# A change to a kernel

A Trainium2 kernel in Tile for eight cores. Each change is traced through the code before it is run; then its result is given, and at the end why.

## The inputs

From the reference program:

~~~python
D_MODEL = 1024
BATCH = 1
SEQ = 512
DEPTH = 2
N_MEM = 256
GROUP_WIDTH = 512
D_MIX = 4 * GROUP_WIDTH
NORM_EPS = 1e-6
RET_HEADS = 4
RET_HEAD_DIM = 128
RET_CHUNK = 128
ROPE_BASE = 10000.0
SSD_HEADS = 8
SSD_HEAD_DIM = 64
SSD_GROUPS = 2
SSD_STATE = 128
SSD_CONV = 4
SSD_CHUNK = 128
SSD_BC = SSD_GROUPS * SSD_STATE
SSD_CONV_DIM = GROUP_WIDTH + 2 * SSD_BC
SSD_NORM_GROUP = GROUP_WIDTH // SSD_GROUPS
DT_MIN = 1e-3
DT_MAX = 1e-1
A_INIT_MIN = 1.0
A_INIT_MAX = 16.0
SB_HEADS = 4
SB_HEAD_DIM = 128
SB_BLOCK = 128
MEM_HEADS = 4
MEM_HEAD_DIM = 128
IN_SIZES = (GROUP_WIDTH, GROUP_WIDTH, GROUP_WIDTH, GROUP_WIDTH,
            SSD_CONV_DIM, GROUP_WIDTH, SSD_HEADS,
            GROUP_WIDTH, GROUP_WIDTH, GROUP_WIDTH, GROUP_WIDTH,
            GROUP_WIDTH, GROUP_WIDTH)
D_IN = sum(IN_SIZES)
kernel_name = 'hymba_style_ret_ssd_stickbreak_mem'
_drawn_inputs = setup_float32
def setup_float32(seed: int = 0) -> dict:
    key = jax.random.key(0)
    ks = jax.random.split(key, 14)
    f32 = jnp.float32
    def gain(k, shape):
        return 1.0 + 0.02 * jax.random.normal(k, shape, f32)
    dt0 = jnp.exp(jax.random.uniform(ks[7], (DEPTH, SSD_HEADS), f32, math.log(DT_MIN), math.log(DT_MAX)))
    return {
        'x': jax.random.normal(ks[0], (BATCH, SEQ, D_MODEL), f32),
        'mem': jax.random.normal(ks[1], (BATCH, N_MEM, D_MODEL), f32),
        'pre_norm_g': gain(ks[2], (DEPTH, D_MODEL)),
        'post_norm_g': gain(ks[3], (DEPTH, D_MODEL)),
        'w_in': jax.random.normal(ks[4], (DEPTH, D_MODEL, D_IN), f32) * D_MODEL ** -0.5,
        'conv_w': jax.random.normal(ks[5], (DEPTH, SSD_CONV, SSD_CONV_DIM), f32) * SSD_CONV ** -0.5,
        'conv_b': 0.02 * jax.random.normal(ks[6], (DEPTH, SSD_CONV_DIM), f32),
        'dt_bias': dt0 + jnp.log(-jnp.expm1(-dt0)),
        'a_log': jnp.log(jax.random.uniform(ks[8], (DEPTH, SSD_HEADS), f32, A_INIT_MIN, A_INIT_MAX)),
        'd_skip': gain(ks[9], (DEPTH, SSD_HEADS)),
        'ssd_norm_g': gain(ks[10], (DEPTH, GROUP_WIDTH)),
        'mem_norm_g': gain(ks[11], (DEPTH, D_MODEL)),
        'w_mem_kv': jax.random.normal(ks[12], (DEPTH, D_MODEL, 2 * GROUP_WIDTH), f32) * D_MODEL ** -0.5,
        'w_out': jax.random.normal(ks[13], (DEPTH, D_MIX, D_MODEL), f32) * D_MIX ** -0.5,
    }
def setup_float32(seed=0):
    import zlib
    import numpy as np
    out = dict(_drawn_inputs(seed))
    spreads = {}
    factors = {'post_norm_g': 2.747, 'd_skip': 5.026, 'ssd_norm_g': 3.499, 'mem_norm_g': 8.0}
    for name, (base, spread) in spreads.items():
        noise = np.random.default_rng([zlib.crc32(name.encode()), seed]).standard_normal(out[name].shape)
        drawn = base * np.exp(spread * noise) if base else spread * noise
        out[name] = jnp.asarray(drawn.astype(out[name].dtype))
    for name, factor in factors.items():
        out[name] = (out[name] * factor).astype(out[name].dtype)
    return out
def setup_inputs():
    return {k: jnp.asarray(v).astype(jnp.bfloat16) for k, v in setup_float32(0).items()}
~~~

## The kernel

This version passes the check below. Lines that stand in the diff are not repeated here, as marked.

~~~python
import numpy as np
import ml_dtypes
import concourse.bass as bass
from concourse import mybir
from contextlib import ExitStack
F32 = mybir.dt.float32
BF = mybir.dt.bfloat16
ACT = mybir.ActivationFunctionType
ALU = mybir.AluOpType
AX = mybir.AxisListType
ENG = mybir.EngineType
GROUPS = [list(range(8))]
NEG = -1.0e30
EPS = 1e-6
SCALE = 128 ** -0.5
OFS = [0, 512, 896, 1152]
def input_shard_spec():
    return {"x": (None, ("core_a", "core_b"), None)}
def _tables():
    bf = ml_dtypes.bfloat16
    d = 128
    inv = 10000.0 ** (-np.arange(0, d, 2, dtype=np.float64) / d)
    t = np.arange(512, dtype=np.float64)
    ang = t[:, None] * inv[None, :]
    cos = np.concatenate([np.cos(ang), np.cos(ang)], 1).T
    sin = np.concatenate([np.sin(ang), np.sin(ang)], 1).T
    g = 1.0 - 2.0 ** (-5.0 - np.arange(4))
    tab = np.zeros((4, 128, 4, 512))
    for h in range(4):
        dk = g[h] ** (256 - t) * SCALE
        dq = g[h] ** (t - 256)
        tab[h, :, 0], tab[h, :, 1] = cos * dk, sin * dk
        tab[h, :, 2], tab[h, :, 3] = cos * dq, sin * dq
    p = np.arange(128)
    rot = np.zeros((128, 128))
    rot[p[64:], p[64:] - 64] = -1.0
    rot[p[:64], p[:64] + 64] = 1.0
    k_, m_ = p[:, None], p[None, :]
    consts = np.stack([
        np.eye(128),
        rot,
        np.where(k_ > m_, -1.0, 0.0),
        -np.ones((128, 128)),
        np.full((128, 128), 1.0 / 128),
        np.where(k_ <= m_, 0.0, NEG),
        np.ones((128, 128)),
        np.where(k_ < m_, 0.0, NEG),
        np.where(k_ <= m_, 1.0, 0.0),
    ], 1)
    cf = np.stack([np.eye(128), np.where(k_ <= m_, 1.0, 0.0), np.ones((128, 128))], 1)
    pc = np.zeros((8, 2))
    pc[:4] = (1.0, 1.0 / 128)
    pc[4:] = (SCALE, 0.0)
    return tab.astype(bf), consts.astype(bf), cf.astype(np.float32), pc.astype(np.float32)
def kernel(tc, ins, outs):
    nc = tc.nc
    V, S, G, PE = nc.vector, nc.scalar, nc.gpsimd, nc.tensor
    out = outs[0]
    pid = nc.partition_id()
    half = pid % 2
    pair = pid // 2
    grp = pid // 4
    hd = pid % 4
    tab_n, consts_n, cf_n, pc_n = _tables()
    tab_d = nc.inline_tensor(tab_n, "ropetab")
    consts_d = nc.inline_tensor(consts_n, "constsb")
    cf_d = nc.inline_tensor(cf_n, "constsf")
    pc_d = nc.inline_tensor(pc_n, "percore")
    es = ExitStack()
    cp = es.enter_context(tc.sbuf_pool(name="const", bufs=1))
    wp = es.enter_context(tc.sbuf_pool(name="wts", bufs=1))
    ap = es.enter_context(tc.sbuf_pool(name="act", bufs=1))
    pj = es.enter_context(tc.psum_pool(name="pj", bufs=3))
    ps = es.enter_context(tc.psum_pool(name="ps", bufs=5))
    def pjt(shape, dt=F32):
        return pj.tile(shape, dt, tag="pj", name="pj")
    def pst(shape, dt=F32):
        return ps.tile(shape, dt, tag="ps", name="ps")
    def st(shape, dt, tag, bufs=1):
        return ap.tile(shape, dt, tag=tag, name=tag, bufs=bufs)
    def mm(o, l, r, start=True, stop=True):
        PE.matmul(o, l, r, start=start, stop=stop, skip_group_check=True)
    def act(o, i, f, **kw):
        return S.activation(o, i, f, **kw)
    flight = []
    def dma(o, i, depth=3):
        d = nc.sync.dma_start(out=o, in_=i)
        if len(flight) >= depth:
            tc.add_manual_dep(d.ins, flight[-depth].ins.name,
                              mybir.DependencyInfo(mybir.DependencyClass.Sync, mybir.DependencyReason.DATA),
                              reason="bounded prefetch")
        flight.append(d)
# ... lines 93 to 100 stand in the diff
    vec = cp.tile([64, 128], BF, name="vec")
    nc.sync.dma_start(out=vec[0:16, :], in_=ins["pre_norm_g"].rearrange("l (k p) -> (l k) p", p=128))
    nc.scalar.dma_start(out=vec[16:32, :], in_=ins["mem_norm_g"].rearrange("l (k p) -> (l k) p", p=128))
    nc.sync.dma_start(out=vec[32:40, :], in_=ins["ssd_norm_g"].rearrange("l (k p) -> (l k) p", p=128))
    for q in range(2):
# ... lines 106 to 112 stand in the diff
        w["out"] = [wp.tile([128, 4, 512], BF, name=f"w_o{i}{l}") for i in range(4)]
        W.append(w)
# ... lines 115 to 138 stand in the diff
    for i, nm in enumerate(("dt_bias", "a_log", "d_skip")):
# ... lines 140 to 166 stand in the diff
    dconv = cp.tile([128, 2, 4, 128], BF, name="dconv")
# ... lines 168 to 190 stand in the diff
        tp = pst([128, 4, 128], BF)
        for j in range(4):
            PE.transpose(tp[:, j, :], hn[:, j * 128:(j + 1) * 128], ident)
# ... lines 194 to 226 stand in the diff
            act(st([128, 1024], BF, "mb", 2)[:], memn[:, b, :], ACT.Square, accum_out=ss[:, b:b + 1])
            for q in range(2):
                tp = pst([128, 4, 128], BF)
                for j in range(4):
                    PE.transpose(tp[:, j, :], memn[:, b, (q * 4 + j) * 128:(q * 4 + j + 1) * 128], ident)
                V.tensor_copy(memT[:, q * 4:(q + 1) * 4, b * 128:(b + 1) * 128], tp[:])
        rsqrt(rmem[:], ss[:], 1.0 / 1024)
        dr = st([128, 2, 128], F32, "dr")
        for b in range(2):
            V.tensor_scalar(dr[:, b, :], identf, rmem[:, b:b + 1], None, ALU.mult)
        rp = pst([128, 2, 128])
        mm(rp[:], onesf, dr[:])
        V.tensor_copy(rbc[:], rp[:])
    def mem_kv(l):
        mg = st([128, 8, 256], BF, "mg")
        V.tensor_tensor(mg[:], memT[:], vt[:, 16 + l * 8:24 + l * 8].unsqueeze(2).to_broadcast([128, 8, 256]), ALU.mult)
# ... lines 243 to 264 stand in the diff
                            vt[:, 32 + l * 4 + t:33 + l * 4 + t], None, ALU.mult)
    def layer(l, hT):
# ... lines 267 to 518 stand in the diff
        V.scalar_tensor_tensor(u[:], u[:], r[:], ssx[:], ALU.mult, ALU.add)
# ... lines 520 to 532 stand in the diff
~~~

## The check

Each version is built for the chip and then run in the instruction-level simulator with its race detector on. The run must end, and the outputs must be finite and agree with the reference within bounds. A version can fail by a data race, a semaphore race, a deadlock, NaN or inf, wrong values, a read of memory that it has not written, or a refusal by the build. The simulator fills memory that was never written with NaN and refuses most reads of bytes that still belong to an earlier tile. Tile gives a tile its slot at its first write; tiles of one tag take their slots in the order in which the code first writes them, while other ready work may be reordered; a deadlock over slots is found when the kernel is built.

## Change 1, to the kernel above

~~~diff
--- before.py
+++ after.py
@@ -93,8 +93,6 @@
         return d
     xf = cp.tile([128, 1024], BF, name="xf")
     nc.sync.dma_start(out=xf[:], in_=ins["x"][0])
-    xb = cp.tile([128, 512], BF, name="xb")
-    nc.scalar.dma_start(out=xb[:], in_=ins["x"][0][:, bass.ds(half * 512, 512)])
     cb = cp.tile([128, 9, 128], BF, name="cb")
     nc.scalar.dma_start(out=cb[:], in_=consts_d[:, :, :])
     ident, rot, ntri, nones, o128, cmask, ones, smask, kmask = (cb[:, i, :] for i in range(9))
@@ -106,7 +104,7 @@
         sl = bass.ds(pid * 64 + q * 512, 64)
         nc.sync.dma_start(out=vec[40:48, q * 64:(q + 1) * 64], in_=ins["conv_w"].rearrange("l k c -> (l k) c")[:, sl])
         nc.scalar.dma_start(out=vec[48:50, q * 64:(q + 1) * 64], in_=ins["conv_b"][:, sl])
-    WID = dict(u=128, g=128, z=64, gm=128, v=136, k=128, q=128, qm=128, mkv=256)
+    WID = dict(z=72, u=128, g=128, gm=128, k=128, q=128, qm=128, v=128, mkv=256)
     W = []
     for l in range(2):
         w = {nm: wp.tile([128, 8, wd], BF, name=f"w_{nm}{l}") for nm, wd in WID.items()}
@@ -115,24 +113,26 @@
     hcol = grp * 3592 + hd * 128
     def ld(dst, l, col, n):
         dma(dst, ins["w_in"][l][:, bass.ds(col, n)].rearrange("(k p) c -> p k c", p=128))
+    def load_zu(l):
+        w = W[l]
+        ld(w["z"][:, :, 0:64], l, pid * 64 + 3072, 64)
+        dma(w["z"][:, :, 64:72], ins["w_in"][l][:, 3584:3592].rearrange("(k p) c -> p k c", p=128))
+        ld(w["u"][:, :, 0:64], l, pid * 64 + 2048, 64)
+        ld(w["u"][:, :, 64:128], l, pid * 64 + 2560, 64)
     def load_in(l):
         w = W[l]
-        ld(w["u"][:, :, 0:64], l, pid * 64 + 2048, 64)
-        ld(w["u"][:, :, 64:128], l, pid * 64 + 2560, 64)
-        ld(w["v"][:, :, 0:128], l, hcol + 1024, 128)
-        dma(w["v"][:, :, 128:136], ins["w_in"][l][:, 3584:3592].rearrange("(k p) c -> p k c", p=128))
         ld(w["g"][:], l, hcol + 1536, 128)
-        ld(w["z"][:], l, pid * 64 + 3072, 64)
         ld(w["gm"][:], l, pair * 128 + 6152, 128)
-        ld(w["qm"][:], l, pair * 128 + 5640, 128)
         ld(w["k"][:], l, hcol + 512, 128)
         ld(w["q"][:], l, hcol, 128)
+        ld(w["qm"][:], l, pair * 128 + 5640, 128)
+        ld(w["v"][:], l, hcol + 1024, 128)
     def load_mkv(l):
         for q in range(2):
             dma(W[l]["mkv"][:, :, q * 128:(q + 1) * 128],
                 ins["w_mem_kv"][l][:, bass.ds(pair * 128 + q * 512, 128)].rearrange("(k p) c -> p k c", p=128))
     def load_out(l):
-        for q in range(4):
+        for q in (0, 2, 3, 1):
             dma(W[l]["out"][q][:],
                 ins["w_out"][l][q * 512:(q + 1) * 512, bass.ds(half * 512, 512)].rearrange("(t p) c -> p t c", p=128))
     scal = cp.tile([128, 3, 16], BF, name="scal")
@@ -140,27 +140,27 @@
         nc.scalar.dma_start(out=scal[:, i, :], in_=ins[nm].rearrange("l h -> (l h)").partition_broadcast(128))
     pc = cp.tile([128, 2], F32, name="pc")
     nc.scalar.dma_start(out=pc[:], in_=pc_d[bass.ds(pid, 1), :].rearrange("a c -> (a c)").partition_broadcast(128))
-    load_in(0)
+    memn = cp.tile([128, 2, 1024], BF, name="memn")
     cf = cp.tile([128, 3, 128], F32, name="cf")
+    tab = cp.tile([128, 4, 512], BF, name="tab")
+    pg = cp.tile([128, 2, 512], BF, name="pg")
+    load_zu(0)
     dma(cf[:], cf_d[:, :, :])
-    identf, cumf, onesf = (cf[:, i, :] for i in range(3))
-    tab = cp.tile([128, 4, 512], BF, name="tab")
-    dma(tab[:], tab_d[bass.ds(hd, 1), :, :, :].rearrange("a p c t -> (a p) c t"))
-    memn = cp.tile([128, 2, 1024], BF, name="memn")
     dma(memn[:], ins["mem"][0].rearrange("(b p) d -> p b d", p=128))
     load_mkv(0)
-    pg = cp.tile([128, 2, 512], BF, name="pg")
+    load_in(0)
+    dma(tab[:], tab_d[bass.ds(hd, 1), :, :, :].rearrange("a p c t -> (a p) c t"))
     for l in range(2):
         dma(pg[:, l, :], ins["post_norm_g"][l, bass.ds(half * 512, 512)].partition_broadcast(128))
     load_out(0)
+    load_mkv(1)
+    load_zu(1)
     load_in(1)
-    load_mkv(1)
     load_out(1)
-    S.preload_act_table_set("natural_log_exp_and_others")
+    identf, cumf, onesf = (cf[:, i, :] for i in range(3))
     epst = cp.tile([128, 1], F32, name="epst")
-    V.memset(epst[:], EPS)
     c30 = cp.tile([128, 1], F32, name="c30")
-    V.memset(c30[:], 30.0)
+    ssx = cp.tile([128, 1], F32, name="ssx")
     xs = cp.tile([128, 512], F32, name="xs")
     vt = cp.tile([128, 50], F32, name="vt")
     pgk = cp.tile([128, 2, 4], F32, name="pgk")
@@ -168,23 +168,28 @@
     sc = cp.tile([128, 3, 2], F32, name="sc")
     nega = cp.tile([128, 2], F32, name="nega")
     dsk = cp.tile([64, 2, 64], BF, name="dsk")
+    memT = cp.tile([128, 8, 256], BF, name="memT")
+    rmem = cp.tile([128, 2], F32, name="rmem")
+    rbc = cp.tile([128, 2, 128], F32, name="rbc")
+    kmT = [cp.tile([128, 2, 256], BF, name=f"kmT{l}") for l in range(2)]
+    vm = [cp.tile([128, 2, 128], BF, name=f"vm{l}") for l in range(2)]
     def rsqrt(o, i, scale, n=128):
         t = st([128] + list(o.shape[1:]), F32, "rst%d" % o.free_size(), 2)
         act(t[0:n], i, ACT.Ln, scale=scale, bias=epst[0:n, :])
         act(o, t[0:n], ACT.Exp, scale=-0.5)
+    def exchange(dsts, srcs, **kw):
+        with tc.collective(replica_groups=GROUPS, shared_outs=[d[:] for d in dsts], sems=len(dsts)) as cc:
+            ns = [cc.remote_dma_broadcast_einops(d[:], s, remote_sem=rs, **kw) for d, s, rs in zip(dsts, srcs, cc.sems)]
+            for d, n, rs in zip(dsts, ns, cc.sems):
+                cc.wait_inc(rs, n, acquire=[d[:]])
+        return dsts
     def gather(dst, src, pat):
-        with tc.collective(replica_groups=GROUPS, shared_outs=[dst[:]], sems=1) as cc:
-            (rs,) = cc.sems
-            n = cc.remote_dma_broadcast_einops(dst[:], src, remote_sem=rs, repeat=pat)
-            cc.wait_inc(rs, n, acquire=[dst[:]])
-        return dst
-    def a2a(src, shape, pat, tag):
-        dst = st(shape, BF, tag)
-        with tc.collective(replica_groups=GROUPS, shared_outs=[dst[:]], sems=1) as cc:
-            (rs,) = cc.sems
-            n = cc.remote_dma_broadcast_einops(dst[:], src, remote_sem=rs, rearrange=pat)
-            cc.wait_inc(rs, n, acquire=[dst[:]])
-        return dst
+        return exchange([dst], [src], repeat=pat)[0]
+    def warm(n):
+        p = pst([128, 512])
+        for _ in range(n):
+            mm(p[:], ident, cbf[:, 0:512])
+    cbf = cb[:].rearrange("p a b -> p (a b)")
     def send_hidden(l, r1):
         hn = st([128, 512], BF, "hn", 2)
         V.tensor_scalar(hn[:], xs[:], r1[:], None, ALU.mult)
@@ -194,33 +199,30 @@
         mine = st([128, 4, 128], BF, "mine", 2)
         V.tensor_tensor(mine[:], tp[:], pgk[:, l, :].unsqueeze(2).to_broadcast([128, 4, 128]), ALU.mult)
         return gather(st([128, 8, 4, 128], BF, "hT"), mine[:], "R p j r -> S p R j r")
-    def setup_scalars():
+    def setup():
+        S.preload_act_table_set("natural_log_exp_and_others")
+        V.memset(epst[:], EPS)
+        V.memset(c30[:], 30.0)
+        r1 = st([128, 1], F32, "r1", 2)
+        act(st([128, 1024], BF, "mb", 2)[:], xf[:], ACT.Square, accum_out=ssx[:])
+        rsqrt(r1[:], ssx[:], 1.0 / 1024)
+        V.tensor_copy(xs[:], xf[:, bass.ds(half * 512, 512)])
+        vps = pst([128, 64], BF)
+        PE.transpose(vps[:, 0:50], vec[0:50, :], ident[0:50, 0:50])
+        V.tensor_copy(vt[:], vps[:, 0:50])
+        for l in range(2):
+            V.tensor_copy(pgk[:, l, :], vt[:, bass.ds(half * 4 + l * 8, 4)])
+        return r1
+    def setup2():
         for l in range(2):
             V.tensor_copy(sc[:, :, l:l + 1], scal[:, :, bass.ds(pid + l * 8, 1)])
         act(nega[:], sc[:, 1, :], ACT.Exp)
         V.tensor_scalar(nega[:], nega[:], -1.0, None, ALU.mult)
         for l in range(2):
             V.tensor_scalar(dsk[:, l, :], ident[0:64, 0:64], sc[0:64, 2, l:l + 1], None, ALU.mult)
-    ssx = cp.tile([128, 1], F32, name="ssx")
-    r1 = st([128, 1], F32, "r1", 2)
-    act(st([128, 1024], BF, "mb", 2)[:], xf[:], ACT.Square, accum_out=ssx[:])
-    rsqrt(r1[:], ssx[:], 1.0 / 1024)
-    V.tensor_copy(xs[:], xb[:])
-    vps = pst([128, 64], BF)
-    PE.transpose(vps[:, 0:50], vec[0:50, :], ident[0:50, 0:50])
-    V.tensor_copy(vt[:], vps[:, 0:50])
-    for l in range(2):
-        V.tensor_copy(pgk[:, l, :], vt[:, bass.ds(half * 4 + l * 8, 4)])
-    hT = send_hidden(0, r1)
-    setup_scalars()
-    for l in range(2):
-        for k in range(4):
-            V.tensor_scalar(dconv[:, l, k, :], ident, vt[:, 40 + l * 4 + k:41 + l * 4 + k], None, ALU.mult)
-    memT = cp.tile([128, 8, 256], BF, name="memT")
-    rmem = cp.tile([128, 2], F32, name="rmem")
-    rbc = cp.tile([128, 2, 128], F32, name="rbc")
-    kmT = [cp.tile([128, 2, 256], BF, name=f"kmT{l}") for l in range(2)]
-    vm = [cp.tile([128, 2, 128], BF, name=f"vm{l}") for l in range(2)]
+        for l in range(2):
+            for k in range(4):
+                V.tensor_scalar(dconv[:, l, k, :], ident, vt[:, 40 + l * 4 + k:41 + l * 4 + k], None, ALU.mult)
     def mem_prep():
         ss = st([128, 2], F32, "mss")
         for b in range(2):
@@ -243,22 +245,24 @@
         kp = pjt([128, 256])
         for k in range(8):
             mm(kp[:], W[l]["mkv"][:, k, 0:128], mg[:, k, :], k == 0, k == 7)
+        vp = pjt([128, 2, 128])
+        for b in range(2):
+            for k in range(8):
+                mm(vp[:, b, :], mg[:, k, b * 128:(b + 1) * 128], W[l]["mkv"][:, k, 128:256], k == 0, k == 7)
+        return kp, vp
+    def mem_kv_finish(l, kp, vp):
         kf = st([128, 256], F32, "kf")
         V.tensor_tensor(kf[:], kp[:], rbc[:].rearrange("p b m -> p (b m)"), ALU.mult)
         V.tensor_copy(kmT[l][:, 0, :], kf[:])
         V.tensor_tensor(kmT[l][:, 1, :], kf[:], kmT[l][:, 0, :], ALU.subtract)
-        vp = pjt([128, 2, 128])
-        for b in range(2):
-            for k in range(8):
-                mm(vp[:, b, :], mg[:, k, b * 128:(b + 1) * 128], W[l]["mkv"][:, k, 128:256], k == 0, k == 7)
         for b in range(2):
             V.tensor_scalar(vm[l][:, b, :], vp[:, b, :], rmem[:, b:b + 1], None, ALU.mult)
     def prep_weights(l):
         wv = W[l]["v"]
         s = st([128, 8], F32, "wvs")
-        V.tensor_reduce(s[:], wv[:, :, 0:128], AX.X, ALU.add)
+        V.tensor_reduce(s[:], wv[:], AX.X, ALU.add)
         V.tensor_scalar(s[:], s[:], pc[:, 1:2], None, ALU.mult)
-        V.tensor_tensor(wv[:, :, 0:128], wv[:, :, 0:128], s[:].unsqueeze(2).to_broadcast([128, 8, 128]), ALU.subtract)
+        V.tensor_tensor(wv[:], wv[:], s[:].unsqueeze(2).to_broadcast([128, 8, 128]), ALU.subtract)
     def scale_wout(l):
         for t in range(4):
             V.tensor_scalar(W[l]["out"][1][:, t, :], W[l]["out"][1][:, t, :],
@@ -267,252 +271,317 @@
         w = W[l]
         kt = [(e, j) for e in range(2) for j in range(4)]
         hq = st([128, 8, 4, 64], BF, "hq")
-        for q in range(2):
-            V.tensor_copy(hq[:, q * 4:(q + 1) * 4, :, :].rearrange("p r j f -> p (r j) f"),
-                          hT[:, q * 4:(q + 1) * 4, :, bass.ds(half * 64, 64)].rearrange("p r j f -> p (r j) f"))
-        def proj(nm, m, own=False):
+        def proj(nm, m, own=False, ks=range(8), p=None):
             n = 256 if own else 512
-            p = pjt([128, n])
+            p = p or pjt([128, n])
             src = hq if own else hT
-            for k, (e, j) in enumerate(kt):
-                mm(p[0:m, :], w[nm][:, k, :], src[:, e::2, j, :], k == 0, k == 7)
+            for k in ks:
+                e, j = kt[k]
+                mm(p[0:m, :], w[nm][:, k, 0:m], src[:, e::2, j, :], k == 0, k == 7)
             return p
+        pz = proj("z", 72, p=pst([128, 512]))
+        dtT = st([72, 512], F32, "dtT")
+        V.tensor_copy(dtT[64:72, :], pz[64:72, :])
+        pu = proj("u", 128)
+        dps = pst([128, 4, 8])
+        for i in range(4):
+            mm(dps[:, i, :], dtT[64:72, i * 128:(i + 1) * 128], identf[64:72, 64:72])
+        dtr = st([128, 4, 1], F32, "dtr")
+        V.tensor_scalar(dtr[:], dps[:, :, bass.ds(pid, 1)], sc[:, 0, l:l + 1], None, ALU.add)
+        dtr = dtr[:].rearrange("p a b -> p (a b)")
+        dl = st([128, 4], F32, "dl")
+        V.tensor_scalar(dl[:], dtr, 30.0, None, ALU.min)
+        act(dl[:], dl[:], ACT.Exp)
+        act(dl[:], dl[:], ACT.Ln, bias=1.0)
         S.preload_act_table_set("silu_and_others")
-        p = proj("u", 128)
         xr = st([128, 515], BF, "xr")
         V.memset(xr[:, 0:3], 0.0)
-        V.tensor_copy(xr[:, 3:515], p[:])
-        prep_weights(l)
-        vv = st([128, 4, 128], BF, "vv")
-        dtr = st([128, 4], F32, "dtr")
-        def values(i):
-            p = pjt([128, 136])
-            for k, (e, j) in enumerate(kt):
-                mm(p[:], hT[:, 2 * i + e, j, :], w["v"][:, k, :], k == 0, k == 7)
-            V.tensor_scalar(dtr[:, i:i + 1], p[:, bass.ds(pid + 128, 1)], sc[:, 0, l:l + 1], None, ALU.add)
-            V.tensor_copy(vv[:, i, :], p[:, 0:128])
-        values(0)
+        V.tensor_copy(xr[:, 3:515], pu[:])
+        gp = proj("g", 128, ks=range(4))
+        V.tensor_tensor(dl[:], dl[:], dtr, ALU.max)
+        da = st([128, 4], F32, "da")
+        V.tensor_scalar(da[:], dl[:], nega[:, l:l + 1], None, ALU.mult)
         cps = pst([128, 512])
         for k in range(4):
             mm(cps[:], dconv[:, l, k, :], xr[:, k:k + 512], k == 0, k == 3)
-        xc = st([128, 512], BF, "xc")
-        act(xc[:], cps[:], ACT.Silu, bias=vt[:, 48 + l:49 + l])
-        bcg = gather(st([64, 8, 512], BF, "bcg"), xc[64:128, :], "R p f -> S p R f")
-        for i in range(1, 4):
-            values(i)
-        gp = proj("g", 128)
-        gate = st([128, 512], BF, "gate")
-        act(gate[:], gp[:], ACT.Silu)
-        pz = proj("z", 64)
-        zs = st([64, 512], BF, "zs")
-        act(zs[:], pz[0:64, :], ACT.Silu)
-        pm = proj("gm", 128, True)
-        gm = st([128, 256], BF, "gm")
-        act(gm[:], pm[:], ACT.Silu)
-        S.preload_act_table_set("natural_log_exp_and_others")
-        dl = st([128, 4], F32, "dl")
-        V.tensor_scalar(dl[:], dtr[:], 30.0, None, ALU.min)
-        act(dl[:], dl[:], ACT.Exp)
-        act(dl[:], dl[:], ACT.Ln, bias=1.0)
-        V.tensor_tensor(dl[:], dl[:], dtr[:], ALU.max)
-        da = st([128, 4], F32, "da")
-        V.tensor_scalar(da[:], dl[:], nega[:, l:l + 1], None, ALU.mult)
-        qmp = proj("qm", 128, True)
-        qmT = st([128, 2, 256], BF, "qmT")
-        V.tensor_scalar(qmT[:, 0, :], qmp[:], SCALE, None, ALU.mult)
-        V.scalar_tensor_tensor(qmT[:, 1, :], qmp[:], SCALE, qmT[:, 0, :], ALU.mult, ALU.subtract)
         ac = pst([128, 4])
         mm(ac[:], cumf, da[:], True, False)
         for i in range(3):
             mm(ac[:, i + 1:4], onesf, da[:, i:i + 1].to_broadcast([128, 3 - i]), False, i == 2)
+        proj("g", 128, ks=range(4, 8), p=gp)
+        xc = st([128, 512], BF, "xc")
+        act(xc[:], cps[:], ACT.Silu, bias=vt[:, 48 + l:49 + l])
+        bcg = gather(st([64, 8, 512], BF, "bcg"), xc[64:128, :], "R p f -> S p R f")
         am = st([128, 2, 4], F32, "am")
         V.tensor_copy(am[:, 0, :], ac[:])
         V.tensor_scalar(am[:, 1, :], ac[:], -1.0, None, ALU.mult)
         dg = st([128, 4, 128], F32, "dg")
         for i in range(4):
             V.tensor_scalar(dg[:, i, :], identf, am[:, 0, i:i + 1], None, ALU.mult)
+        for q in range(2):
+            V.tensor_copy(hq[:, q * 4:(q + 1) * 4, :, :].rearrange("p r j f -> p (r j) f"),
+                          hT[:, q * 4:(q + 1) * 4, :, bass.ds(half * 64, 64)].rearrange("p r j f -> p (r j) f"))
+        zs = st([64, 512], BF, "zs")
+        act(zs[:], pz[0:64, :], ACT.Silu)
+        gate = st([128, 512], BF, "gate")
+        act(gate[:], gp[:], ACT.Silu)
         xtp = pst([128, 4, 64], BF)
         for i in range(4):
             PE.transpose(xtp[:, i, :], xc[0:64, i * 128:(i + 1) * 128], ident[0:64, 0:64])
         xdt = st([128, 4, 64], BF, "xdt")
         V.tensor_tensor(xdt[:], xtp[:], dl[:].unsqueeze(2).to_broadcast([128, 4, 64]), ALU.mult)
+        pm = proj("gm", 128, True)
+        gm = st([128, 256], BF, "gm")
+        act(gm[:], pm[:], ACT.Silu)
+        S.preload_act_table_set("natural_log_exp_and_others")
+        abc = pst([128, 512])
+        mm(abc[:], onesf, dg[:].rearrange("p i n -> p (i n)"))
+        dm = st([128, 4, 128], F32, "dm")
+        V.tensor_tensor(dm[:], abc[:].rearrange("p (i n) -> p i n", i=4), cmask.unsqueeze(1).to_broadcast([128, 4, 128]), ALU.add)
+        kp = proj("k", 128)
+        L = st([128, 1280], BF, "L")
+        for j in range(4):
+            act(L[:, OFS[j]:OFS[j] + 128], dm[:, j, :], ACT.Exp, bias=am[:, 1, j:j + 1])
+            if j < 3:
+                act(L[:, OFS[j] + 128:OFS[j] + 512 - 128 * j], abc[:, (j + 1) * 128:512], ACT.Exp, bias=am[:, 1, j:j + 1])
+        kT = st([128, 512], BF, "kT")
+        act(kT[:], kp[:], ACT.Copy)
         bc = st([128, 2, 512], BF, "bc")
         for q in range(2):
             for e in range(2):
                 V.tensor_copy(bc[e * 64:(e + 1) * 64, q, :], bcg[:, bass.ds(grp * 2 + (q * 4 + e), 1), :].rearrange("p a f -> p (a f)"))
-        kp = proj("k", 128)
-        kT = st([128, 512], BF, "kT")
-        act(kT[:], kp[:], ACT.Copy)
-        abc, abm = pst([128, 512]), pst([128, 512])
-        dgf = dg[:].rearrange("p i n -> p (i n)")
-        mm(abm[:], onesf, dgf, True, False)
-        for i in range(4):
-            mm(abm[:, i * 128:(i + 1) * 128], ident, cmask, False, i == 3)
-        mm(abc[:], onesf, dgf)
-        qp = proj("q", 128)
-        qT = st([128, 512], BF, "qT")
-        V.tensor_scalar(qT[:], qp[:], pc[:, 0:1], None, ALU.mult)
-        o = st([128, 4, 2, 128], BF, "o")
-        om = st([128, 4, 2, 64], BF, "om")
-        oss = st([64, 4, 2, 128], BF, "oss")
-        L = st([128, 1280], BF, "L")
-        def ssd():
-            M = st([128, 1280], BF, "M")
+        if l == 0:
+            mem_kv_finish(0, *mem_kv(0))
+            prep_weights(0)
+        M = st([128, 1280], BF, "M")
+        for j in range(4):
+            wd = 512 - 128 * j
+            cbp = pjt([128, 512])
+            mm(cbp[:, 0:wd], bc[:, 0, j * 128:(j + 1) * 128], bc[:, 1, j * 128:512])
+            V.tensor_tensor(M[:, OFS[j]:OFS[j] + wd], cbp[:, 0:wd], L[:, OFS[j]:OFS[j] + wd], ALU.mult)
+        oa = st([128, 4, 2, 256], BF, "oa")
+        vv = st([128, 4, 128], BF, "vv")
+        qmT = st([128, 2, 256], BF, "qmT")
+        pe_ = st([128, 2, 256], BF, "pe_")
+        pT = st([128, 2, 256], BF, "pT")
+        sm = st([128, 2], F32, "sm")
+        mx = st([128, 2], F32, "mx")
+        def ssd_pe():
             yss = pst([64, 512])
             mm(yss[:], dsk[:, l, :], xc[0:64, :], True, False)
             for j in range(4):
-                wd = 512 - 128 * j
-                act(L[:, OFS[j]:OFS[j] + 128], abm[:, j * 128:(j + 1) * 128], ACT.Exp, bias=am[:, 1, j:j + 1])
-                if j < 3:
-                    act(L[:, OFS[j] + 128:OFS[j] + 512 - 128 * j], abc[:, (j + 1) * 128:512], ACT.Exp, bias=am[:, 1, j:j + 1])
-                cbp = pjt([128, 512])
-                mm(cbp[:, 0:wd], bc[:, 0, j * 128:(j + 1) * 128], bc[:, 1, j * 128:512])
-                V.tensor_tensor(M[:, OFS[j]:OFS[j] + wd], cbp[:, 0:wd], L[:, OFS[j]:OFS[j] + wd], ALU.mult)
-                mm(yss[:, j * 128:512], xdt[:, j, :], M[:, OFS[j]:OFS[j] + wd], False, j == 3)
-            V.tensor_tensor(oss[:, :, 0, :], yss[:].rearrange("p (a f) -> p a f", a=4), zs[:].rearrange("p (a f) -> p a f", a=4), ALU.mult)
-            V.tensor_copy(oss[:, :, 1, :], oss[:, :, 0, :])
-        def memory():
+                mm(yss[:, j * 128:512], xdt[:, j, :], M[:, OFS[j]:OFS[j] + 512 - 128 * j], False, j == 3)
+            return yss
+        def ssd_gate(yss):
+            y4, z4 = yss[:].rearrange("p (a f) -> p a f", a=4), zs[:].rearrange("p (a f) -> p a f", a=4)
+            for th in range(2):
+                V.tensor_tensor(oa[th * 64:(th + 1) * 64, :, 0, 192:256], y4[:, :, th * 64:(th + 1) * 64],
+                                z4[:, :, th * 64:(th + 1) * 64], ALU.mult)
+        def values():
+            p = pjt([128, 4, 128])
+            for i in range(4):
+                for k, (e, j) in enumerate(kt):
+                    mm(p[:, i, :], hT[:, 2 * i + e, j, :], w["v"][:, k, :], k == 0, k == 7)
+            return p
+        def qm_split(qmp):
+            V.tensor_scalar(qmT[:, 0, :], qmp[:], SCALE, None, ALU.mult)
+            V.scalar_tensor_tensor(qmT[:, 1, :], qmp[:], SCALE, qmT[:, 0, :], ALU.mult, ALU.subtract)
+        def mem_logits():
             ml = pjt([128, 2, 256])
             for b in range(2):
                 for i, (qa, ka) in enumerate(((0, 0), (0, 1), (1, 0))):
                     mm(ml[:, b, :], qmT[:, qa, b * 128:(b + 1) * 128], kmT[l][:, ka, :], i == 0, i == 2)
-            mx = st([128, 2], F32, "mx")
+            return ml
+        def mem_max(ml):
             V.tensor_reduce(mx[:], ml[:], AX.X, ALU.max, negate=True)
-            pe_ = st([128, 2, 256], BF, "pe_")
-            sm = st([128, 2], F32, "sm")
+        def mem_exp(ml):
             for b in range(2):
                 act(pe_[:, b, :], ml[:, b, :], ACT.Exp, bias=mx[:, b:b + 1], accum_out=sm[:, b:b + 1])
+        def mem_scale():
             V.reciprocal(sm[:], sm[:])
             for b in range(2):
                 V.tensor_scalar(pe_[:, b, :], pe_[:, b, :], sm[:, b:b + 1], None, ALU.mult)
+        def mem_t():
             pt = pjt([128, 2, 256], BF)
             for b in range(2):
                 for m in range(2):
                     PE.transpose(pt[:, m, b * 128:(b + 1) * 128], pe_[:, b, m * 128:(m + 1) * 128], ident)
-            pT = st([128, 2, 256], BF, "pT")
             V.tensor_copy(pT[:], pt[:])
+        def mem_y():
             ym = pjt([128, 256])
             for m in range(2):
                 mm(ym[:], vm[l][:, m, :], pT[:, m, :], m == 0, m == 1)
-            V.tensor_tensor(om[:, :, 0, :], ym[:].rearrange("p (a f) -> p a f", a=4), gm[:].rearrange("p (a f) -> p a f", a=4), ALU.mult)
-            V.tensor_copy(om[:, :, 1, :], om[:, :, 0, :])
-        if l == 0:
-            mem_prep()
-            mem_kv(0)
-        memory()
-        ssd()
-        def seg(tiles, j):
-            return tiles[j][:, 0:512 - 128 * j] if j < 3 else tiles[2][:, 256:384]
+            V.tensor_tensor(oa[:, :, 0, 128:192], ym[:].rearrange("p (a f) -> p a f", a=4), gm[:].rearrange("p (a f) -> p a f", a=4), ALU.mult)
+            V.tensor_copy(oa[:, :, 1, 128:256], oa[:, :, 0, 128:256])
+        def emit(y, f):
+            V.tensor_tensor(oa[:, :, 0, 0:128], y.rearrange("p (a f) -> p a f", a=4), f.rearrange("p (a f) -> p a f", a=4), ALU.mult)
+            V.tensor_copy(oa[:, :, 1, 0:128], oa[:, :, 0, 0:128])
         def sat(tl, j, lo, n):
             b = 256 if j == 3 else 0
             return tl[min(j, 2)][:, b + lo:b + lo + n]
+        rng = {2: (896, 384), 1: (512, 384), 0: (0, 512)}
         def stick():
+            qp = proj("q", 128)
+            qT = st([128, 512], BF, "qT")
+            V.tensor_scalar(qT[:], qp[:], pc[:, 0:1], None, ALU.mult)
+            qmp = proj("qm", 128, True)
             lg = [pst([128, 512]), pst([128, 384]), pst([128, 384])]
             for j in (3, 2, 1, 0):
                 mm(sat(lg, j, 0, 512 - 128 * j), kT[:, j * 128:(j + 1) * 128], qT[:, j * 128:512], j != 2, False)
-                mm(sat(lg, j, 0, 128), ident, smask, False, False)
+                mm(sat(lg, j, 0, 128), ident, smask, False, j != 3)
             ex = st([128, 1280], F32, "ex")
-            spf = st([128, 1280], F32, "spf")
             spb = st([128, 1280], BF, "spb")
-            rng = {2: (896, 384), 1: (512, 384), 0: (0, 512)}
-            for b in (2, 1, 0):
-                a, n = rng[b]
-                act(ex[:, a:a + n], lg[b][:, 0:n], ACT.Relu, scale=-1.0, bias=c30[:])
-                act(ex[:, a:a + n], ex[:, a:a + n], ACT.Exp, scale=-1.0, bias=c30[:])
-                act(ex[:, a:a + n], ex[:, a:a + n], ACT.Ln, bias=1.0)
-                V.tensor_tensor(spf[:, a:a + n], lg[b][:, 0:n], ex[:, a:a + n], ALU.max)
-                G.tensor_copy(spb[:, a:a + n], spf[:, a:a + n])
-            for j in (3, 2, 1, 0):
-                n = 512 - 128 * j
-                mm(sat(lg, j, 0, n), ntri, spb[:, OFS[j]:OFS[j] + n], False, j == 3)
-                for j2 in range(3, j, -1):
-                    n2 = 512 - 128 * j2
-                    mm(sat(lg, j, (j2 - j) * 128, n2), nones, spb[:, OFS[j2]:OFS[j2] + n2], False, j2 == j + 1)
+            lb = st([128, 1280], BF, "lb")
             wt = st([128, 1280], BF, "wt")
             for b in (2, 1, 0):
                 a, n = rng[b]
-                V.tensor_tensor(ex[:, a:a + n], lg[b][:, 0:n], spf[:, a:a + n], ALU.subtract)
-                act(wt[:, a:a + n], ex[:, a:a + n], ACT.Exp)
+                V.tensor_scalar(ex[:, a:a + n], lg[b][:, 0:n], 30.0, None, ALU.min)
+                act(ex[:, a:a + n], ex[:, a:a + n], ACT.Exp)
+                act(ex[:, a:a + n], ex[:, a:a + n], ACT.Ln, bias=1.0)
+            qm_split(qmp)
+            ml = mem_logits()
+            mem_max(ml)
+            yss = ssd_pe()
+            vp = values()
+            def sp(b):
+                a, n = rng[b]
+                V.tensor_tensor(spb[:, a:a + n], lg[b][:, 0:n], ex[:, a:a + n], ALU.max)
+                V.scalar_tensor_tensor(lb[:, a:a + n], lg[b][:, 0:n], 30.0, ex[:, a:a + n], ALU.min, ALU.subtract)
+            def tail(b):
+                js = (3, 2) if b == 2 else (b,)
+                for j in js:
+                    n = 512 - 128 * j
+                    mm(sat(lg, j, 0, n), ntri, spb[:, OFS[j]:OFS[j] + n], j != 2, False)
+                    mm(sat(lg, j, 0, n), ident, lb[:, OFS[j]:OFS[j] + n], False, j == 3)
+                    for j2 in range(3, j, -1):
+                        n2 = 512 - 128 * j2
+                        mm(sat(lg, j, (j2 - j) * 128, n2), nones, spb[:, OFS[j2]:OFS[j2] + n2], False, j2 == j + 1)
+            def weights(b):
+                a, n = rng[b]
+                act(wt[:, a:a + n], lg[b][:, 0:n], ACT.Exp)
+            sp(2)
+            ssd_gate(yss)
+            sp(1)
+            V.tensor_copy(vv[:], vp[:])
+            sp(0)
+            mem_exp(ml)
+            tail(2)
+            weights(2)
+            tail(1)
+            weights(1)
+            tail(0)
+            weights(0)
+            mem_scale()
+            mem_t()
             y = pst([128, 512])
-            for j in range(4):
+            for j in (3, 2, 1, 0):
                 n = 512 - 128 * j
-                mm(y[:, j * 128:512], vv[:, j, :], wt[:, OFS[j]:OFS[j] + n], j == 0, j == 3)
-            V.tensor_tensor(o[:, :, 0, :], y[:].rearrange("p (a f) -> p a f", a=4), gate[:].rearrange("p (a f) -> p a f", a=4), ALU.mult)
-            V.tensor_copy(o[:, :, 1, :], o[:, :, 0, :])
+                if j == 0:
+                    mem_y()
+                mm(y[:, j * 128:512], vv[:, j, :], wt[:, OFS[j]:OFS[j] + n], j == 3, j == 0)
+            emit(y[:], gate[:])
         def retention():
             rt = {}
-            for nm, src, b in (("kr", kT, 0), ("qr", qT, 2)):
+            def rope(nm, src, b):
                 t1 = st([128, 2, 512], BF, "rp", 2)
                 V.tensor_tensor(t1[:, 0, :], src[:], tab[:, b, :], ALU.mult)
                 V.tensor_tensor(t1[:, 1, :], src[:], tab[:, b + 1, :], ALU.mult)
+                return t1
+            def rotate(nm, t1):
                 r = pst([128, 512])
                 mm(r[:], ident, t1[:, 0, :], True, False)
                 mm(r[:], rot, t1[:, 1, :], False, True)
                 rt[nm] = st([128, 512], BF, nm)
                 act(rt[nm][:], r[:], ACT.Copy)
+            qp = proj("q", 128)
+            tk = rope("kr", kT, 0)
+            rotate("kr", tk)
+            tq = rope("qr", qp, 2)
+            qmp = proj("qm", 128, True)
+            qm_split(qmp)
+            yss = ssd_pe()
+            rotate("qr", tq)
+            ml = mem_logits()
+            mem_max(ml)
+            mem_exp(ml)
+            ssd_gate(yss)
+            vp = values()
+            V.tensor_copy(vv[:], vp[:])
             sT = st([128, 1280], BF, "wt")
             y = pst([128, 512])
             for j in range(4):
                 n = 512 - 128 * j
-                s = pst([128, 512])
+                s = pjt([128, 512])
                 mm(s[:, 0:n], rt["kr"][:, j * 128:(j + 1) * 128], rt["qr"][:, j * 128:512])
                 V.tensor_tensor(sT[:, OFS[j]:OFS[j] + 128], s[:, 0:128], kmask, ALU.mult)
                 if j < 3:
                     act(sT[:, OFS[j] + 128:OFS[j] + n], s[:, 128:n], ACT.Copy)
+            mem_scale()
+            mem_t()
+            for j in range(4):
+                n = 512 - 128 * j
                 mm(y[:, j * 128:512], vv[:, j, :], sT[:, OFS[j]:OFS[j] + n], j == 0, j == 3)
             y2 = st([128, 512], BF, "y2")
             act(y2[:], y[:], ACT.Square)
+            yg = st([128, 512], F32, "yg")
+            V.tensor_tensor(yg[:], y[:], gate[:], ALU.mult)
+            mem_y()
             vr = pst([128, 512])
             mm(vr[:], o128, y2[:])
             rv = st([128, 512], F32, "rv")
             rsqrt(rv[:], vr[:], 1.0)
-            V.tensor_tensor(rv[:], rv[:], gate[:], ALU.mult)
-            V.tensor_tensor(o[:, :, 0, :], y[:].rearrange("p (a f) -> p a f", a=4), rv[:].rearrange("p (a f) -> p a f", a=4), ALU.mult)
-            V.tensor_copy(o[:, :, 1, :], o[:, :, 0, :])
+            emit(yg[:], rv[:])
         with tc.If(pid < 4) as cmp:
             retention()
         with cmp.Else():
             stick()
-        if l == 0:
-            mem_kv(1)
+        (r,) = exchange([st([128, 8, 256], BF, "ra")], [oa[:].rearrange("p a e f -> p (a e) f")],
+                        rearrange="R p S f -> S p R f")
         scale_wout(l)
-        r_ss = a2a(oss[:].rearrange("p a e f -> p (a e) f"), [64, 8, 128], "R p S f -> S p R f", "r_ss")
-        r_o = a2a(o[:].rearrange("p a e f -> p (a e) f"), [128, 8, 128], "R p S f -> S p R f", "r_o")
-        r_m = a2a(om[:].rearrange("p a e f -> p (a e) f"), [128, 8, 64], "R p S f -> S p R f", "r_m")
-        sq = st([64, 8, 128], BF, "sq")
-        act(sq[:], r_ss[:], ACT.Square)
-        gs = pst([128, 2, 128])
-        for g in range(2):
-            for i in range(4):
-                mm(gs[:, g, :], ones[0:64, :], sq[:, g * 4 + i, :], i == 0, i == 3)
-        rg = st([128, 2, 128], F32, "rg")
-        rsqrt(rg[:], gs[:], 1.0 / 256)
+        warm(6)
+        sq = st([128, 8, 64], BF, "sq")
+        act(sq[:], r[:, :, 192:256], ACT.Square)
+        yo = pst([128, 512])
+        lst = [(t, r[:, t, 0:128]) for t in range(4)] + [(8 + t, r[:, 4 + t, 0:128]) for t in range(4)]
+        rm = st([128, 8, 64], BF, "rm")
+        V.tensor_copy(rm[:], r[:, :, 128:192])
+        lst += [(12 + t, rm[:, 2 * t:2 * t + 2, :].rearrange("p a f -> p (a f)")) for t in range(4)]
         sn = st([128, 4, 128], BF, "sn")
-        for e in range(2):
-            for g in range(2):
-                V.tensor_tensor(sn[e * 64:(e + 1) * 64, g * 2:(g + 1) * 2, :], r_ss[:, g * 4 + e:g * 4 + 4:2, :],
-                                rg[0:64, g:g + 1, :].to_broadcast([64, 2, 128]), ALU.mult)
-        yo = pst([128, 512])
-        lst = [(t, r_o[:, t, :]) for t in range(4)] + [(8 + t, r_o[:, 4 + t, :]) for t in range(4)]
-        lst += [(12 + t, r_m[:, 2 * t:2 * t + 2, :].rearrange("p a f -> p (a f)")) for t in range(4)]
         lst += [(4 + t, sn[:, t, :]) for t in range(4)]
         for i, (t, lh) in enumerate(lst):
+            if i == 4:
+                gs = pst([128, 2, 128])
+                for th in range(2):
+                    for k in range(4):
+                        h = slice(th * 64, (th + 1) * 64)
+                        mm(gs[:, :, h], ones[h, :], sq[h, k::4, :], k == 0, k == 3)
+                rg = st([128, 2, 128], F32, "rg")
+                rsqrt(rg[:], gs[:], 1.0 / 256)
+                for g in range(2):
+                    for e in range(2):
+                        for th in range(2):
+                            h = slice(th * 64, (th + 1) * 64)
+                            V.tensor_tensor(sn[e * 64:(e + 1) * 64, g * 2:(g + 1) * 2, h], r[h, g * 4 + e:g * 4 + 4:2, 192:256],
+                                            rg[h, g:g + 1, h].to_broadcast([64, 2, 64]), ALU.mult)
             mm(yo[:], lh, w["out"][t // 4][:, t % 4, :], i == 0, i == 15)
         stats = st([128, 4], F32, "stats", 2)
         t = st([128, 512], F32, "yt")
+        V.memset(stats[:, 3:4], 0.0)
         act(st([128, 512], BF, "junk", 2)[:], yo[:], ACT.Square, accum_out=stats[:, 0:1])
         V.tensor_tensor(t[:], yo[:], pg[:, l, :], ALU.mult)
-        V.memset(stats[:, 3:4], 0.0)
         act(st([128, 512], BF, "junk", 2)[:], t[:], ACT.Square, accum_out=stats[:, 1:2])
         V.scalar_tensor_tensor(st([128, 512], BF, "junk2")[:], xs[:], 2.0, t[:], ALU.mult, ALU.mult, accum_out=stats[:, 2:3])
         sg = gather(st([128, 8, 4], F32, "sg"), stats[:], "R p f -> S p R f")
+        if l == 0:
+            kv1 = mem_kv(1)
         tot = st([128, 1, 4], F32, "tot", 2)
         V.tensor_tensor(tot[:], sg[:, bass.ds(pair * 2, 1), :], sg[:, bass.ds(pair * 2 + 1, 1), :], ALU.add)
         r = st([128, 1], F32, "rr", 2)
         rsqrt(r[:], tot[:, 0, 0:1], 1.0 / 1024)
         if l == 1:
-            xo = st([128, 512], BF, "xo")
-            V.scalar_tensor_tensor(xo[:], t[:], r[:], xs[:], ALU.mult, ALU.add)
+            xo = st([128, 2, 256], BF, "xo")
+            for c in range(2):
+                V.scalar_tensor_tensor(xo[:, c, :], t[:, c * 256:(c + 1) * 256], r[:], xs[:, c * 256:(c + 1) * 256], ALU.mult, ALU.add)
             return xo
         u = st([128, 1], F32, "u")
         V.scalar_tensor_tensor(u[:], tot[:, 0, 1:2], r[:], tot[:, 0, 2:3], ALU.mult, ALU.add)
@@ -520,13 +589,23 @@
         V.scalar_tensor_tensor(xs[:], t[:], r[:], xs[:], ALU.mult, ALU.add)
         r1 = st([128, 1], F32, "r1", 2)
         rsqrt(r1[:], u[:], 1.0 / 1024)
-        return r1
-    with tc.manual_schedule(engines={ENG.Activation}):
-        r1 = layer(0, hT)
         hT = send_hidden(1, r1)
+        mem_kv_finish(1, *kv1)
+        prep_weights(1)
+        warm(8)
+        return hT
+    with tc.manual_schedule(engines={ENG.Activation, ENG.DVE, ENG.PE}):
+        r1 = setup()
+        hT = send_hidden(0, r1)
+        setup2()
+        mem_prep()
+        hT = layer(0, hT)
         xo = layer(1, hT)
-    fin = gather(st([128, 8, 512], BF, "hT"), xo[:], "R p f -> S p R f")
-    for hf in range(2):
-        [nc.sync, nc.scalar][hf].dma_start(out=out[0].rearrange("(r p) c -> p r c", p=128)[:, :, hf * 512:(hf + 1) * 512],
-                                           in_=fin[:, hf::2, :])
+        fin = [st([128, 8, 256], BF, tg) for tg in ("ra", "hT")]
+        exchange(fin, [xo[:, c, :] for c in range(2)], repeat="R p f -> S p R f")
+        for c in range(2):
+            for e in range(2):
+                [nc.sync, nc.scalar][e].dma_start(
+                    out=out[0].rearrange("(r p) c -> p r c", p=128)[:, :, e * 512 + c * 256:e * 512 + (c + 1) * 256],
+                    in_=fin[c][:, e::2, :])
     es.close()
~~~

### Trace

1. The diff, in order.
- Tile `xb` and its load go.
- `WID`: `z` 64 to 72 (takes the dt columns), `v` 136 to 128; loads are regrouped and `load_out` runs 0, 2, 3, 1.
- Const tiles move up; `c30` loses its reader.
- `exchange` replaces `a2a`; `gather` wraps it; `warm` is new.
- Setup code becomes `setup`, `setup2`; `mem_kv` is split from `mem_kv_finish`.
- `layer`: `pz` moves to tag `ps`; `dtT`, `dps`, `dm`, `oa`, `lb`, `yg`, `rm` are new; `o`, `om`, `oss`, `spf` go.
- `stick` rewrites its banks in `tail`; `values` fills one bank.
- After the heads: one exchange to `ra`, a new `gs` sum over two partition halves, `sn` by halves.
- Manual order now covers Activation, DVE and PE; the final output goes in two pieces.

2. Loads. `w["z"][:, :, 0:64]` and `[64:72]` fill all 72 columns; `proj("z", 72)` reads `0:m` = 0:72. `w["v"]` is loaded whole at 128. `xs` now reads `xf[:, bass.ds(half * 512, 512)]`, the same elements as `xb`. `epst` gets its memset in `setup` before the first `rsqrt`. `identf`, `onesf` and `cbf` are bound before any call that uses them. These close.

3. Does the dt path read unwritten rows? `V.tensor_copy(dtT[64:72, :], pz[64:72, :])` writes exactly what `dtT[64:72, i * 128:(i + 1) * 128]` reads; rows 0 to 63 are never read. For i = 0 and 3 the product with `identf[64:72, 64:72]` puts the eight dt values of 128 tokens in `dps[:, i, :]`, and `bass.ds(pid, 1)` takes one. Each matmul has start set, which clears bits and not data; nothing accumulates across i. All four use the same rows of the array. Closed.

4. Slots of `ps` (five). In order: `pz`0, `dps`1, `cps`2, `ac`3, `xtp`4, `abc`5. `abc` needs a slot that one of these five has freed, and the last readers of all five stand earlier, that of `pz` being `act(zs[:], pz[0:64, :], ACT.Silu)`. In `stick`: `lg[2]`6, `lg[1]`7, `lg[0]`8, `yss`9, `y`10; `y` takes `abc`'s slot, whose readers (`dm`, `L`) are earlier. In `retention`: 6, `yss`7, 8, `y`9, `vr`10, likewise. No wait points forward in program order.

5. Slots of `pj` (three). `retention`: `qp`, `qmp`, `ml`, `vp`, four `s`, `pt`, `ym`. `vp` needs `qp`, read by `rope("qr", qp, 2)` before; `s` for j = 1 needs `ml`, read by `mem_exp` before; j = 2 needs `vp`, copied to `vv` before. `stick`: `pt` needs `qmp`, `ym` needs `ml`, both read earlier. `kv1` holds two slots across `send_hidden`, which uses only `ps`. No deadlock.

6. Does `tail` overwrite logits still needed? `sp(2)`, `sp(1)`, `sp(0)` read every `lg[b]` into `spb` and `lb` before `tail(2)`. In `lg[2]`, j = 3 has start True on columns 256:384 and clears the bank's bits; j = 2 has start False on 0:256, finds them clear and overwrites, then `ident, lb` adds. For j = 1 and 0 the start covers the whole tile. At a masked element `lg` is about -1e30: exp gives 0, Ln(1) gives 0, `spb` is 0, `lb` is -1e30, and the weight is 0. Above 30, `ex` is about 30, so `spb` is `lg` and `lb` near 0. Finite and the same formula.

7. Reversed `y` loop: j = 3 starts on 384:512 and clears the bank; j = 2 adds there and overwrites 256:384; j = 0 ends it. `mem_y` in between uses another bank. In `values` the four groups run one after another, so a later start clears only bits of a finished group. Closed by the `has_written` rule of the Trainium skill's PSUM page.

8. Is `oa` fully written before it is sent? `emit` writes 0:128 for both e; `mem_y` writes 128:192 for e = 0, `ssd_gate` 192:256 for e = 0 in both partition halves, and `V.tensor_copy(oa[:, :, 1, 128:256], oa[:, :, 0, 128:256])` copies both. In both branches `ssd_gate` precedes `mem_y`. Full.

9. Layout after the exchange. `r[th*64+p, R, 192+f]` is channel p of SSD head R at token th*64+f. `sq[h, k::4, :]` picks heads k and k+4, that is g = 0 and 1: a [64, 2, 64] moving operand for `gs[:, :, h]`. `sn` for g = 1, e = 1 reads heads 5 and 7 into partitions 64:128 of slots 2 and 3: right. Both DVE inputs start at partition 0 or both at 64. The indices are right.

10. The same loop as the array runs it: `mm(gs[:, :, h], ones[h, :], sq[h, k::4, :], k == 0, k == 3)`. For th = 0, k = 0..3, the operands lie on partitions 0:64, so row groups 0 and 1. For th = 1 they lie on 64:128, row groups 2 and 3. `gs` is [128, 2, 128] fp32, 1 KiB per partition: one tile, one bank, all four quadrants. The fourth matmul of th = 0 and the first of th = 1 are neighbours on PE and share no array row. What orders their writes to the bank?

11. The Trainium skill's PSUM page states that different row tiles may not access one PSUM bank at the same time, that software must order them, and that on one bank and quadrant such writes, in one tiling mode, raise `PSUM_COLLISION` at four or more fp32 columns. Here each writes 128 columns. Disjoint columns do not help, since the rule is by bank and quadrant. The tensor-engine page lets matmuls on distinct row groups run concurrently, about 4 ns apart; completing in program order does not keep them from overlapping. No semaphore or other engine stands between the two, and Tile gives two TensorE instructions queue order only, which does not cover row tiles. The old code took both groups from `ones[0:64, :]`, one row tile. The suspicion stands, in each layer.

12. Other partial-row matmuls: `yss` mixes K = 64 with K = 128, which share rows 0:64, so the two are not disjoint tiles. The `dps` matmuls all sit at row 64. `xtp` uses rows 0:64 only. `gs` is the only bank with two disjoint row tiles.

13. Final part: `fin` takes tags `ra` and `hT` at [128, 8, 256]; both earlier tiles' readers are in layer 1, before. `xo[:, c, :]` is written for c = 0 and 1. Output columns e*512 + c*256 cover 1024 once. Activation tables: `dl`'s Exp and Ln come before the silu preload, all four Silu uses before the return. Closed.

14. Weighing: slots, values, coverage and layout close. The one fault met is in `gs`: th = 0 and th = 1 write one bank from disjoint row tiles with no ordering beyond the queue. It is first met in layer 0 after the exchange. Whether the simulator checks two PE writes against each other is not shown, so a pass remains possible; the forecast is a PSUM bank conflict.

Verdict before the run: it fails with a data race (chance of passing: 42 in 100).

### Result

The version failed with a data race.

~~~text
concourse.bass_interp.WorkerRaceCondition: Worker process crashed during simulation: 1 (exit code 1), 2 (exit code 1), 3 (exit code 1), 4 (exit code 1), 5 (exit code 1), 6 (exit code 1), 7 (exit code 1), 8 (exit code 1)
Worker 1 raised bass_rust.PsumBankConflict: PSUM bank conflict (core 0): PE WRITE(ps_790) and the earlier PE WRITE(ps_790) both use PSUM bank 4, partitions 0-31, and nothing orders them: the earlier instruction is PE instruction #388 and engine PE is only synchronized with PE instructions through #360. PSUM collision: two Tensor Engine matmuls from different row tiles (stationary operands at SBUF partitions 0 and 64, tiling mode 64x128) write the same PSUM bank quadrant (partitions 0-127 and 0-127) without ordering. The PE array runs different row tiles of one tiling mode concurrently; on trn2 [cut]
Prior Instruction I-794 :  PE Matmult out=[dt.float32@ps_790_set:[[256, 128], [128, 2], [1, 64]]] in=[dt.bfloat16@sq_780_set+192:[[512, 64], [256, 2], [1, 64]], dt.bfloat16@cb_118_set+768:[[1152, 64], [1, 128]]] start_tensor_calc=False stop_tensor_calc=True tile_size=(64, 128) tile_position=(0, 0) ldweights=False  layer=timed_kernel
Current Instruction I-795 :  PE Matmult out=[dt.float32@ps_790_set+64:[[256, 128], [128, 2], [1, 64]]] in=[dt.bfloat16@sq_780_set+32768:[[512, 64], [256, 2], [1, 64]], dt.bfloat16@cb_118_set+74496:[[1152, 64], [1, 128]]] start_tensor_calc=True stop_tensor_calc=False tile_size=(64, 128) tile_position=(64, 0) ldweights=False  layer=timed_kernel
Prior Instruction Traceback:
File "kernel.py", line 602, in kernel
hT = layer(0, hT)
File "kernel.py", line 557, in layer
mm(gs[:, :, h], ones[h, :], sq[h, k::4, :], k == 0, k == 3)
File "kernel.py", line 82, in mm
PE.matmul(o, l, r, start=start, stop=stop, skip_group_check=Tru
~~~

## Trying a fix

Steps 10 and 11 found this fault: I-794 is the last matmul of th = 0 at row 0, I-795 the first of th = 1 at row 64, and both write `ps_790` in bank 4. Each row tile needs its own PSUM tile, which keeps the two-half layout.

~~~diff
--- before.py
+++ after.py
@@ -551,11 +551,12 @@
         for i, (t, lh) in enumerate(lst):
             if i == 4:
-                gs = pst([128, 2, 128])
+                gs = [pst([128, 2, 64]) for _ in range(2)]
                 for th in range(2):
                     for k in range(4):
                         h = slice(th * 64, (th + 1) * 64)
-                        mm(gs[:, :, h], ones[h, :], sq[h, k::4, :], k == 0, k == 3)
+                        mm(gs[th][:], ones[h, :], sq[h, k::4, :], k == 0, k == 3)
                 rg = st([128, 2, 128], F32, "rg")
-                rsqrt(rg[:], gs[:], 1.0 / 256)
+                for th in range(2):
+                    rsqrt(rg[:, :, th * 64:(th + 1) * 64], gs[th][:], 1.0 / 256)
                 for g in range(2):
                     for e in range(2):
~~~

Two live tiles never share a bank, so the row tiles write apart. With `yo`, three of the five `ps` slots are live, and earlier tiles' uses all precede. Each `rsqrt` fills its 64 columns of `rg`, which `sn` reads as before; its scratch has 128 elements instead of 256, so space does not grow. The remaining risk is a fault in the exchanges, the second layer or the final output that the first stop hid. Chance of passing: 79 in 100.

The patched version passed the check.

The run confirms that separate `gs` tiles clear the conflict and that the rest of both layers and the final output pass; the patched version was not run on a chip. The patch cures the fault and adds no order: the two halves may still overlap, in different banks. It costs one more `ps` slot and a second `rsqrt` per layer. Reading the first half between the two groups of one tile would order them instead, untried, without that overlap.

## Why change 1 failed

The rule is on the Trainium skill's PSUM page: writes to one bank and quadrant from different row tiles of one tiling mode must be ordered by software, and disjoint columns do not separate them.

The kernel before change 1 took both groups from `ones[0:64, :]`, one row tile, so queue order was enough there.

The fault is real on a chip too: for such writes the page measures error 1004 at four or more fp32 columns per matmul.

The trace in hindsight. Steps 10 and 11 decided it, and they hold. The result settles the doubt of step 14, "Whether the simulator checks two PE writes against each other is not shown": it does, and it tells row tiles apart. Step 12's claim that `gs` is the sole such bank fits the patched version, which changes only the `gs` tiles, their matmuls and their `rsqrt` calls and passes. No second fault showed.

To carry over. Give each row tile its own PSUM tile, or order the writes.
